# A change to a kernel

A Trainium2 kernel in Tile for eight cores. Each change is traced through the code before it is run; then its result is given, and at the end why.

## The inputs

From the reference program:

~~~python
D_MODEL = 1024
BATCH = 1
SEQ = 512
DEPTH = 2
N_MEM = 256
HEAD_DIM = 64
DSA_HEADS = 6
GDN_HEADS = 6
MEM_HEADS = 4
DSA_W = DSA_HEADS * HEAD_DIM
GDN_W = GDN_HEADS * HEAD_DIM
MEM_W = MEM_HEADS * HEAD_DIM
MIX_W = DSA_W + GDN_W + MEM_W
IDX_HEADS = 8
IDX_DIM = 32
TOPK_MAX = 256
Q_BLOCK = 128
GDN_CHUNK = 64
CONV_WIDTH = 4
NUM_BUCKETS = 32
MAX_DISTANCE = 128
D_FF = 2816
EPS = 1e-6
IN_SPLIT_SIZES = (
    DSA_W, DSA_W, DSA_W,
    IDX_HEADS * IDX_DIM, IDX_DIM, IDX_HEADS,
    GDN_W, GDN_W, GDN_W, GDN_W,
    GDN_HEADS, GDN_HEADS,
    MEM_W,
)
IN_W = sum(IN_SPLIT_SIZES)
kernel_name = 'hybrid_dsa_gdn_memory_macaron'
_drawn_inputs = setup_float32
def setup_float32(seed: int = 0) -> dict:
    key = jax.random.key(0)
    ks = jax.random.split(key, 24)
    nrm = lambda k, shape, scale: jax.random.normal(k, shape, jnp.float32) * scale
    gain = lambda k, shape: 1.0 + 0.05 * jax.random.normal(k, shape, jnp.float32)
    return {
        'x': nrm(ks[0], (BATCH, SEQ, D_MODEL), 1.0),
        'mem': nrm(ks[1], (BATCH, N_MEM, D_MODEL), 1.0),
        'ffn1_norm': gain(ks[2], (DEPTH, D_MODEL)),
        'ffn1_w_gate': nrm(ks[3], (DEPTH, D_MODEL, D_FF), D_MODEL ** -0.5),
        'ffn1_w_up': nrm(ks[4], (DEPTH, D_MODEL, D_FF), D_MODEL ** -0.5),
        'ffn1_w_down': nrm(ks[5], (DEPTH, D_FF, D_MODEL), D_FF ** -0.5),
        'mix_norm': gain(ks[6], (DEPTH, D_MODEL)),
        'w_in': nrm(ks[7], (DEPTH, D_MODEL, IN_W), D_MODEL ** -0.5),
        'dsa_q_norm': gain(ks[8], (DEPTH, HEAD_DIM)),
        'dsa_k_norm': gain(ks[9], (DEPTH, HEAD_DIM)),
        'rel_bias': nrm(ks[10], (NUM_BUCKETS, DSA_HEADS), 0.5),
        'gdn_conv': nrm(ks[11], (DEPTH, CONV_WIDTH, 3 * GDN_W), CONV_WIDTH ** -0.5),
        'gdn_A_log': jnp.log(jax.random.uniform(ks[12], (DEPTH, GDN_HEADS), jnp.float32, 1.0, 16.0)),
        'gdn_dt_bias': nrm(ks[13], (DEPTH, GDN_HEADS), 0.1),
        'gdn_out_norm': gain(ks[14], (DEPTH, HEAD_DIM)),
        'mem_norm': gain(ks[15], (DEPTH, D_MODEL)),
        'w_mem_kv': nrm(ks[16], (DEPTH, D_MODEL, 2 * MEM_W), D_MODEL ** -0.5),
        'mem_q_norm': gain(ks[17], (DEPTH, HEAD_DIM)),
        'mem_k_norm': gain(ks[18], (DEPTH, HEAD_DIM)),
        'w_out': nrm(ks[19], (DEPTH, MIX_W, D_MODEL), MIX_W ** -0.5),
        'ffn2_norm': gain(ks[20], (DEPTH, D_MODEL)),
        'ffn2_w_gate': nrm(ks[21], (DEPTH, D_MODEL, D_FF), D_MODEL ** -0.5),
        'ffn2_w_up': nrm(ks[22], (DEPTH, D_MODEL, D_FF), D_MODEL ** -0.5),
        'ffn2_w_down': nrm(ks[23], (DEPTH, D_FF, D_MODEL), D_FF ** -0.5),
    }
def setup_float32(seed=0):
    import zlib
    import numpy as np
    out = dict(_drawn_inputs(seed))
    spreads = {}
    factors = {'dsa_q_norm': 6.141,
     'dsa_k_norm': 5.895,
     'gdn_dt_bias': 5.069,
     'mem_norm': 7.448,
     'mem_q_norm': 8.0,
     'mem_k_norm': 8.0}
    for name, (base, spread) in spreads.items():
        noise = np.random.default_rng([zlib.crc32(name.encode()), seed]).standard_normal(out[name].shape)
        drawn = base * np.exp(spread * noise) if base else spread * noise
        out[name] = __import__('jax').numpy.asarray(drawn.astype(out[name].dtype))
    for name, factor in factors.items():
        out[name] = (out[name] * factor).astype(out[name].dtype)
    return out
def setup_inputs():
    return {k: jnp.asarray(v).astype(jnp.bfloat16) for k, v in setup_float32(0).items()}
~~~

## The kernel

This version passes the check below. Parts that the changes do not touch are left out, as marked.

~~~python
import math
import numpy as np
import ml_dtypes
import concourse.bass as bass
from concourse import mybir
F32 = mybir.dt.float32
F16 = mybir.dt.float16
BF16 = mybir.dt.bfloat16
I32 = mybir.dt.int32
ACT = mybir.ActivationFunctionType
ALU = mybir.AluOpType
AX = mybir.AxisListType
GROUPS = [list(range(8))]
EPS = 1e-6
ACT_SET = "natural_log_exp_and_others"
CORES = ("core_a", "core_b", "hbm")
NEG = -1e30
DEPTH_LOADS = 3
def input_shard_spec():
    col = (None, None, CORES)
    row = (None, CORES, None)
    return {
        "x": (None, CORES, None),
        "ffn1_w_gate": col, "ffn1_w_up": col, "ffn1_w_down": row,
        "w_mem_kv": col,
        "ffn2_w_gate": col, "ffn2_w_up": col, "ffn2_w_down": row,
    }
def _bucket_line():
    dist = np.arange(0, 512)
    n = np.maximum(dist, 0)
    nf = np.maximum(n, 1).astype(np.float32)
    large = 16 + (np.log(nf / np.float32(16)) / np.float32(math.log(128 / 16)) * np.float32(16)).astype(np.int32)
    large = np.minimum(large, 31)
    return np.where(n < 16, n, large)
def _consts():
# ... lines 36 to 52 left out
    c["m_lt"] = np.tile(np.stack([low, upp], 1)[:, :, None, :], (2, 1, 4, 1)).astype(ml_dtypes.bfloat16)
    c["m_up"] = np.tile(dia, (2, 1)).astype(ml_dtypes.bfloat16)
# ... lines 55 to 76 left out
    own = np.zeros((8, 128, 266), np.float32)
# ... lines 78 to 87 left out
    for nm, parts in PACKS.items():
        c[nm] = np.concatenate([np.ascontiguousarray(c[p]).reshape(128, -1) for p in parts], axis=1)
    return c
PACKS = {
# ... lines 92 to 98 left out
    def __init__(self, ap):
        self.ap = ap
    def __getitem__(self, i):
        return self.ap[i]
def kernel(tc, ins, outs):
    nc = tc.nc
    with tc.sbuf_pool(name="sb", bufs=1) as pool, tc.psum_pool(name="ps", bufs=4) as psum, \
            tc.tile_pool(name="dr", bufs=1, space=bass.MemoryType.DRAM) as dram:
        _body(tc, nc, ins, outs, pool, psum, dram)
def _body(tc, nc, ins, outs, pool, psum, dram):
    V, S, G, PE = nc.vector, nc.scalar, nc.gpsimd, nc.tensor
    def bank(name, shape=None, dt=F32, tag="o"):
        return psum.tile(shape or [128, 512], dt, name=name, tag="ps_" + tag, bufs=4)
# ... lines 112 to 114 left out
        def __enter__(self):
            phases[0] += 1
            self.cm = tc.sbuf_pool(name=f"ph{phases[0]}", bufs=1, reuse_waits="tile")
            self.old = cur[0]
            cur[0] = self.cm.__enter__()
        def __exit__(self, *a):
            cur[0] = self.old
            return self.cm.__exit__(*a)
    def sb(name, shape, dt=F32, tag=None, bufs=None, keep=False):
        return (pool if keep else cur[0]).tile(shape, dt, name=name, tag=tag or name, **({"bufs": bufs} if bufs else {}))
    consts = _consts()
    C = {}
    def load_const(n):
        a = consts[n]
        dt = {np.dtype(np.float32): F32, np.dtype(np.float16): F16}.get(a.dtype, BF16)
        t = (tmp if n == "line" else pool).tile(list(a.shape), dt, name="c_" + n)
        nc.sync.dma_start(out=t[:], in_=nc.inline_tensor(a, name="k_" + n)[:])
        C[n] = t
        o = 0
        for p in PACKS.get(n, ()):
            w = consts[p][0].size
            v = t[:, o:o + w]
            if consts[p].ndim == 3:
                v = v.rearrange("p (a b) -> p a b", b=consts[p].shape[2])
            elif consts[p].ndim == 4:
                v = v.rearrange("p (a b c) -> p a b c", b=consts[p].shape[2], c=consts[p].shape[3])
            C[p] = Sub(v)
            o += w
# ... lines 143 to 145 left out
    pool_sb = sb
    def sb(name, shape, dt=F32, tag=None, bufs=None, keep=False):
        return pool_sb(name, shape, dt, tag, bufs, keep or cur[0] is tmp and building[0])
    building = [True]
    xin = tmp.tile([64, 1024], BF16, name="xin")
    nc.sync.dma_start(out=xin[:], in_=ins["x"][0])
    load_const("idbf")
    grow1 = sb("grow1", [16, 128], BF16)
    nc.sync.dma_start(out=grow1[:], in_=ins["ffn1_norm"][:, :].rearrange("l (k p) -> (l k) p", p=128))
    FW = {}
    flying = []
    gate = [None]
    def sync_dep(a, b):
        tc.add_manual_dep(a, b.name, mybir.DependencyInfo(mybir.DependencyClass.Sync, mybir.DependencyReason.DATA), reason="load order")
    def bulk(out, in_, cut=None):
        n = out.shape[1]
        cut = cut or n
        for o in range(0, n, cut):
            d = nc.sync.dma_start(out=out[:, o:o + cut], in_=in_[:, o:o + cut])
            flying.append(d.ins)
            if len(flying) > DEPTH_LOADS:
                sync_dep(d.ins, flying[-1 - DEPTH_LOADS])
            if gate[0] is not None:
                sync_dep(d.ins, gate[0])
                gate[0] = None
    def load_ffn(l, f):
        wg = sb("wg", [128, 8, 352], BF16, bufs=2, keep=True)
        wu = sb("wu", [128, 8, 352], BF16, bufs=2, keep=True)
        wd = sb("wd", [128, 3, 1024], BF16, bufs=2, keep=True)
        bulk(wg[:], ins[f + "_w_gate"][l].rearrange("(k p) f -> p k f", p=128), 4)
        bulk(wu[:], ins[f + "_w_up"][l].rearrange("(k p) f -> p k f", p=128), 4)
        src = ins[f + "_w_down"][l]
        bulk(wd[:, 0:2, :], src[0:256, :].rearrange("(k p) f -> p k f", p=128), 1)
        bulk(wd[0:96, 2:3, :], src[256:352, :].unsqueeze(1))
        FW[l, f] = (wg, wu, wd)
    MW = {}
    def load_mix(l, late=True):
        w = ins["w_in"][l].rearrange("(k p) f -> p k f", p=128)
        t = {}
        def own(n, a, b):
            t[n] = sb("w_" + n, [128, 8, b - a], BF16, keep=True)
            bulk(t[n][:], w[:, :, a:b], 4)
        own("i", 1152, 1448)
        own("m", 2996, 3252)
        gw = t["g"] = sb("w_g", [128, 8, 194], BF16, keep=True)
        for i, (o, n) in enumerate(((1448, 64), (1832, 64), (2216, 64))):
            bulk(gw[:, :, 64 * i:64 * i + n], w[:, :, bass.ds(head * 64 + o, n)])
        for i, o in enumerate((2984, 2990)):
            bulk(gw[:, :, 192 + i:193 + i], w[:, :, bass.ds(head + o, 1)])
        own("k", 384, 768)
        own("v", 768, 1152)
        own("q", 0, 384)
        own("z", 2600, 2984)
        MW["mix", l] = t
    def load_wo(l):
        wo = MW["mix", l]["o"] = sb("w_o", [128, 8, 1024], BF16, keep=True)
        src = ins["w_out"][l].rearrange("(k p) f -> p k f", p=128)
        bulk(wo[:], src, 2)
    load_ffn(0, "ffn1")
    load_const("line")
    rb = sb("rb", [33, 6], BF16)
    V.memset(rb[:], NEG)
    nc.sync.dma_start(out=rb[0:32, :], in_=ins["rel_bias"][:, :])
    load_const("pk16")
    pid = nc.sync.partition_id()
    head = pid % 6
    grow = sb("grow", [74, 128], BF16)
    for i, n in enumerate(("mix_norm", "ffn2_norm", "mem_norm")):
        nc.sync.dma_start(out=grow[16 * i:16 * i + 16, :], in_=ins[n][:, :].rearrange("l (k p) -> (l k) p", p=128))
    membf = tmp.tile([128, 2, 1024], BF16, name="membf")
    nc.sync.dma_start(out=membf[:], in_=ins["mem"][0].rearrange("(m p) d -> p m d", p=128))
    wkv = sb("wkv", [128, 2, 8, 64], BF16, keep=True)
    for l in range(2):
        nc.sync.dma_start(out=wkv[:, l], in_=ins["w_mem_kv"][l].rearrange("(k p) f -> p k f", p=128))
    load_const("pk32")
    for i, n in enumerate(("dsa_q_norm", "dsa_k_norm", "mem_q_norm", "mem_k_norm", "gdn_out_norm")):
        for d in range(2):
            nc.sync.dma_start(out=grow[48 + 2 * i:50 + 2 * i, 64 * d:64 * d + 64], in_=ins[n][:, :])
    conv = ins["gdn_conv"][:, :, :].rearrange("l j c -> (l j) c")
    for r0, d, o in ((58, 0, 0), (58, 1, 384), (66, 0, 768), (66, 1, 768)):
        nc.sync.dma_start(out=grow[r0:r0 + 8, 64 * d:64 * d + 64], in_=conv[:, bass.ds(head * 64 + o, 64)])
    load_const("pkbf")
    ownt = sb("ownt", [128, 266], F32)
    nc.sync.dma_start(out=ownt[:], in_=nc.inline_tensor(consts["own"], name="k_own")[bass.ds(pid, 1)].rearrange("o p f -> p (o f)"))
    abf = sb("abf", [128, 2, 2], BF16)
    for i, n in enumerate(("gdn_A_log", "gdn_dt_bias")):
        nc.sync.dma_start(out=abf[:, i, :], in_=ins[n][:, bass.ds(head, 1)].rearrange("l o -> o l").partition_broadcast(128))
    ones = sb("ones", [128, 128], BF16)
    V.memset(ones[:], 1.0)
# ... lines 235 to 243 left out
    V.tensor_copy(out=xT[:], in_=px[:])
    pg = bank("pg", [128, 16], BF16)
    PE.transpose(pg[:], grow1[:], C["idbf"][0:16, 0:16])
    V.tensor_copy(out=gain1[:], in_=pg[:])
    def make_gain():
        pg = bank("pg", [128, 74], BF16)
        PE.transpose(pg[:], grow[:], C["idbf"][0:74, 0:74])
        V.tensor_copy(out=gain[:], in_=pg[:])
    def gcol(i, l):
        c = 48 + 2 * i + l
        return gain[:, c:c + 1]
    def ngain(i, l):
        if i == 0:
            return gain1[:, 8 * l:8 * l + 8]
        c = 16 * (i - 1) + 8 * l
        return gain[:, c:c + 8]
    def rsq(out, in_, scale, bias=0.0):
        S.activation(out=out, in_=in_, func=ACT.Ln, scale=scale, bias=epsc[0:in_.shape[0]])
        S.activation(out=out, in_=out, func=ACT.Exp, scale=-0.5, bias=bias)
    def sigmoid(out, in_):
        S.activation(out=out, in_=in_, func=ACT.Exp, scale=-1.0)
        S.activation(out=out, in_=out, func=ACT.Ln, bias=1.0)
        last_sig[0] = S.activation(out=out, in_=out, func=ACT.Exp, scale=-1.0).ins
    last_sig = [None]
    last_out = [None]
    last_y = [None]
    def warm(t, n, after):
        with tc.issue_after(after):
            for i in range(n):
                PE.matmul(t[:].rearrange("p a b -> p (a b)"), lhsT=zer2[:], rhs=C["selq"][:].rearrange("p a b c -> p (a b c)")[:, 0:512],
                          start=fresh[0] is not t, stop=True, skip_group_check=True)
                fresh[0] = t
    fresh = [None]
    last_a = [None]
    last_gu = [None]
    last_ms = [None]
    def norm(t0, n, g, out32=None, out16=None):
        xs = xT[:, :, t0:t0 + n]
        sq = sb("nsq", [128, 8, n], BF16, tag=f"nsq{n}", bufs=1 if n == 64 else 2)
        S.activation(out=sq[:], in_=xs, func=ACT.Square)
        xg = sb("nxg", [128, 8, n], F32, tag="eU" if n == 64 else "nxg", bufs=1 if n == 64 else 2)
        V.tensor_tensor(out=xg[:], in0=xs, in1=g.unsqueeze(2).to_broadcast([128, 8, n]), op=ALU.mult)
        ms = bank("ms")
        for k in range(8):
            last_ms[0] = PE.matmul(ms[:, 0:n], lhsT=ones[:], rhs=sq[:, k, :], start=k == 0, stop=k == 7).ins
        r = sb("nr", [128, n], F32, tag=f"nr{n}", bufs=2)
        rsq(r[:], ms[:, 0:n], 1.0 / 1024)
        rb_ = r[:].unsqueeze(1).to_broadcast([128, 8, n])
        V.tensor_tensor(out=(out32 if out32 is not None else out16), in0=xg[:], in1=rb_, op=ALU.mult)
    def all_gather(dst, src, nm, stream=None):
        with tc.collective(replica_groups=GROUPS, shared_outs=[dst[:]], sems=1, stream=stream) as cc:
            (s,) = cc.sems
            inc = cc.remote_dma_broadcast_einops(dst[:], src, remote_sem=s, repeat="R p f -> S p R f")
            cc.wait_inc(s, inc, acquire=[dst[:]])
    def all_to_all(dst, src, nm, stream=None):
        with tc.collective(replica_groups=GROUPS, shared_outs=[dst[:]], sems=1, stream=stream) as cc:
            (s,) = cc.sems
            inc = cc.remote_dma_broadcast_einops(dst[:], src, remote_sem=s, rearrange="R p S f -> S p R f")
            cc.wait_inc(s, inc, acquire=[dst[:]])
    HB = sb("HB", [128, 2, 8, 256], F16, keep=True)
    def gather_h(half, g):
        hs = sb("hs", [128, 8, 32], F16, bufs=2)
        norm(32 * half, 32, g, out16=hs[:])
        H = Sub(HB[:, half])
        all_gather(H, hs[:].rearrange("p k t -> p (k t)"), "H", stream=f"half{half}")
        return H
# ... lines 310 to 329 left out
    def ffn_mm(half, H, w, mid=None, gu0=None):
        wd = w[2]
        acts = ffn_acts(half, H, w, gu0)
        if mid:
            with tc.issue_after(last_a[0]), tc.issue_after(last_sig[0]), tc.issue_after(last_gu[0]):
                mid()
        Y = sb("Y", [128, 8, 8, 32], F16, bufs=2)
        for dp in range(4):
            y = bank("y", [128, 2, 256])
            for i in range(2):
                d = 2 * dp + i
                for ft, (a, m) in enumerate(acts):
                    PE.matmul(y[:, i, :], lhsT=wd[0:m, ft, d * 128:(d + 1) * 128], rhs=a[0:m], start=ft == 0, stop=ft == 2)
            dst = Y[:, :, 2 * dp:2 * dp + 2, :].rearrange("p s k t -> p k s t")
            src = y[:].rearrange("p k (s t) -> p k s t", s=8)
            if dp % 2:
                V.tensor_scalar(out=dst, in0=src, scalar1=0.5, scalar2=None, op0=ALU.mult)
            else:
                last_y[0] = S.activation(out=dst, in_=src, func=ACT.Copy, scale=0.5).ins
        return Y
    def select_own(half):
        xsel = sb("xsel", [128, 8, 8, 32], F16, bufs=2)
        for k in range(0, 8, 2):
            V.tensor_tensor(out=xsel[:, k:k + 2], in0=xT[:, k:k + 2, 32 * half:32 * half + 32].unsqueeze(2).to_broadcast([128, 2, 8, 32]),
                            in1=ownt[:, 258:266].unsqueeze(1).unsqueeze(3).to_broadcast([128, 2, 8, 32]), op=ALU.mult)
        return xsel
    def last_mm(half, H, w, xsel, gu0=None):
        wd = w[2]
        acts = ffn_acts(half, H, w, gu0)
        Y = sb("Y", [128, 8, 256], F16, tag="Y", bufs=2)
        Yf = Y[:].rearrange("p s f -> p (s f)")
        for a in range(2):
            for h in range(2):
                y = bank("y")
                for ft, (act, m) in enumerate(acts):
                    PE.matmul(y[:], lhsT=act[0:m, 128 * a:128 * a + 128], rhs=wd[0:m, ft, 512 * h:512 * h + 512], start=ft == 0, stop=ft == 2, skip_group_check=True)
                    if ft == 0:
                        for k in range(4):
                            PE.matmul(y[:, 128 * k:128 * k + 128], lhsT=xsel[:, 4 * h + k, 4 * a:4 * a + 4, :].rearrange("p s t -> p (s t)"), rhs=C["id16"][:],
                                      start=False, stop=False, skip_group_check=True)
                o = 1024 * a + 512 * h
                if h:
                    V.tensor_scalar(out=Yf[:, o:o + 512], in0=y[:], scalar1=0.5, scalar2=None, op0=ALU.mult)
                else:
                    S.activation(out=Yf[:, o:o + 512], in_=y[:], func=ACT.Copy, scale=0.5)
        return Y
    def last_send(half, Y):
        Rv = sb("Rv", [128, 8, 256], F16, bufs=2, keep=True)
        all_to_all(Rv, Y[:], "Y", stream=f"half{half}")
        return Rv
    def ffn_send(half, Y):
        Rv = sb("Rv", [128, 8, 256], F16, bufs=2, keep=True)
        all_to_all(Rv, Y[:].rearrange("p s k t -> p s (k t)"), "Y", stream=f"half{half}")
        return Rv
    def ffn_reduce(half, Rv):
        red = bank("red")
        for r in range(8):
            PE.matmul(red[:, 0:256], lhsT=C["id16"][:], rhs=Rv[:, r, :], start=r == 0, stop=r == 7)
        xs = xT[:, :, 32 * half:32 * half + 32]
        V.tensor_tensor(out=xs, in0=xs, in1=red[:, 0:256].rearrange("p (k t) -> p k t", k=8), op=ALU.add)
    memT = sb("memT", [128, 8, 256], BF16)
    rm = sb("rm", [128, 2], F32)
    def mem_common():
        for k2 in range(4):
            pm = bank("pm", [128, 2, 256], BF16)
            for i in range(2):
                for m in range(2):
                    k = 2 * k2 + i
                    PE.transpose(pm[:, i, 128 * m:128 * m + 128], membf[:, m, 128 * k:128 * k + 128], C["idbf"][:])
            V.tensor_copy(out=memT[:, 2 * k2:2 * k2 + 2, :], in_=pm[:])
        msj = sb("msj", [128, 1024], BF16)
        with tc.issue_after(last_y[0]):
            for m in range(2):
                S.activation(out=msj[:], in_=membf[:, m, :], func=ACT.Square, accum_out=rm[:, m:m + 1])
        rsq(rm[:], rm[:], 1.0 / 1024)
    def mem_weights(l):
        gf = sb("gf", [128, 8, 64], F32)
        ghi = sb("ghi", [128, 8, 64], F16)
        glo = sb("glo", [128, 8, 64], F16)
        V.tensor_tensor(out=gf[:], in0=wkv[:, l], in1=ngain(3, l).unsqueeze(2).to_broadcast([128, 8, 64]), op=ALU.mult)
        S.copy(out=ghi[:], in_=gf[:])
        V.tensor_tensor(out=glo[:], in0=gf[:], in1=ghi[:], op=ALU.subtract)
        return ghi, glo
    def mem_prepare(l, ghi, glo):
        p = bank("pkv", [128, 2, 64])
        for m in range(2):
            for i, w in enumerate((ghi, glo)):
                for k in range(8):
                    PE.matmul(p[:, m, :], lhsT=memT[:, k, 128 * m:128 * m + 128], rhs=w[:, k, :], start=i == 0 and k == 0, stop=i == 1 and k == 7)
        kn = sb("kn", [128, 2, 64], F32)
        pay = sb("pay", [128, 384], F16, keep=True)
        kss = sb("kss", [128, 2], F32)
        ksq = sb("ksq", [128, 64], F32)
        V.tensor_tensor(out=kn[:], in0=p[:], in1=rm[:].unsqueeze(2).to_broadcast([128, 2, 64]), op=ALU.mult)
        V.tensor_copy(out=pay[:, 256:384], in_=kn[:].rearrange("p a b -> p (a b)"))
        for m in range(2):
            S.activation(out=ksq[:], in_=kn[:, m, :], func=ACT.Square, accum_out=kss[:, m:m + 1])
        rsq(kss[:], kss[:], 1.0 / 64)
        V.tensor_tensor(out=kn[:], in0=kn[:], in1=kss[:].unsqueeze(2).to_broadcast([128, 2, 64]), op=ALU.mult)
        pt = bank("pt", [64, 256])
        for m in range(2):
            PE.transpose(pt[:, 128 * m:128 * m + 128], kn[:, m, :], C["id32"][:])
        kg = sb("kg", [64, 256], F32)
        S.activation(out=kg[:], in_=pt[:], func=ACT.Copy, scale=gcol(3, l)[0:64])
        V.tensor_copy(out=pay[0:64, 0:256], in_=kg[:])
        V.tensor_tensor(out=pay[64:128, 0:256], in0=kg[:], in1=pay[0:64, 0:256], op=ALU.subtract)
        return pay
    diag = sb("diag", [128, 2, 4, 128], F16)
    diagv = sb("diagv", [64, 2, 4, 64], F16)
# ... lines 439 to 443 left out
    bias = sb("bias", [128, 3, 512], BF16, keep=True)
    lsb = tmp.tile([6, 1024], BF16, name="lsb")
    def make_bias():
        pl = [bank("pl0"), bank("pl1")]
        for i in range(2):
            PE.matmul(pl[i][0:6, :], lhsT=rb[:], rhs=C["line"][:, 512 * i:512 * i + 512], start=True, stop=True)
            S.copy(out=lsb[:, 512 * i:512 * i + 512], in_=pl[i][0:6, :])
        dline = dram.tile([6, 1536], BF16, name="dline")
        nc.sync.dma_start(out=dline[:, bass.ds(64 * pid, 1024)], in_=lsb[:])
        for h in range(6):
            src = dline[h:h + 1, 448:960]
            src = bass.AP(src.tensor, src.offset, [[1, 64], [1, 512]])
            nc.sync.dma_start(out=bias[64 * (h % 2):64 * (h % 2) + 64, h // 2, :], in_=src)
# ... lines 457 to 463 left out
    def make_taps(l):
        for j in range(4):
            c = 58 + 4 * l + j
            V.tensor_scalar(out=diag[:, l, j, :], in0=C["id16"][:], scalar1=gain[:, c:c + 1], scalar2=None, op0=ALU.mult)
            c = 66 + 4 * l + j
            V.tensor_scalar(out=diagv[:, l, j, :], in0=C["id16"][0:64, 0:64], scalar1=gain[0:64, c:c + 1], scalar2=None, op0=ALU.mult)
    def zeros():
        for t in (zer2, Q2):
            G.memset(t[:], 0.0)
        G.memset(pqk[:, 0:4], 0.0)
        G.memset(pv[:, 0:4], 0.0)
        G.memset(lnb[0:64, :], math.log(1 / 8))
        G.memset(lnb[64:128, :], 0.0)
        G.memset(lno[:], math.log(1 / 64))
    def late_constants():
        make_taps(0)
        V.tensor_copy(out=ab32[:], in_=abf[:])
        S.activation(out=nA[:], in_=ab32[:, 0, :], func=ACT.Exp)
        V.tensor_scalar(out=nA[:], in0=nA[:], scalar1=-1.0, scalar2=None, op0=ALU.mult)
        for l in range(2):
            V.tensor_scalar(out=q8[:, l:l + 1], in0=gcol(0, l), scalar1=0.125, scalar2=None, op0=ALU.mult)
            V.tensor_scalar(out=q8[:, 2 + l:3 + l], in0=gcol(2, l), scalar1=0.125, scalar2=None, op0=ALU.mult)
    hh = sb("hh", [128, 8, 64], F16, keep=True)
    hl = sb("hl", [128, 8, 64], F16, keep=True)
    def mix_norm(i, l):
        t = slice(32 * i, 32 * i + 32)
        h32 = sb("h32", [128, 8, 32], F32, bufs=2)
        norm(32 * i, 32, ngain(1, l), out32=h32[:])
        S.copy(out=hh[:, :, t], in_=h32[:])
        V.tensor_tensor(out=hl[:, :, t], in0=h32[:], in1=hh[:, :, t], op=ALU.subtract)
    def mixer(l, pay):
        W = MW["mix", l]
        gw = W["g"]
        def proj(out, wt, c0, n, lo=False):
            for i, h in enumerate((hh, hl) if lo else (hh,)):
                for k in range(8):
                    PE.matmul(out, lhsT=wt[:, k, c0:c0 + n], rhs=h[:, k, :], start=(i == 0 and k == 0), stop=(i == int(lo) and k == 7))
        HM = Sub(HB[:].rearrange("p a r c -> p (a r c)").rearrange("p (r c) -> p r c", r=8))
        all_gather(HM, hh[:].rearrange("p k t -> p (k t)"), "HM")
        HMv = HM[:].rearrange("p r (k t) -> p r k t", k=8)
        pk = bank("pk", [128, 64])
        proj(pk[0:40, :], W["i"], 256, 40, lo=True)
        kst = sb("kst", [96, 64], F16)
        S.copy(out=kst[0:32], in_=pk[0:32])
        V.tensor_copy(out=kst[32:64], in_=pk[0:32])
        V.tensor_tensor(out=kst[64:96], in0=pk[0:32], in1=kst[0:32], op=ALU.subtract)
        KST = sb("KST", [96, 8, 64], F16)
        all_gather(KST, kst[:], "kst", stream="idx")
        MEMKV = sb("MEMKV", [128, 8, 384], F16)
        all_gather(MEMKV, pay[:], "mem", stream="idx")
        pq = bank("pq", [128, 2, 64])
        for j in range(2):
            proj(pq[:, j, :], W["i"], 128 * j, 128, lo=True)
        qhl = sb("qhl", [128, 2, 2, 64], F16)
        S.copy(out=qhl[:, 0], in_=pq[:])
        V.tensor_tensor(out=qhl[:, 1], in0=pq[:], in1=qhl[:, 0], op=ALU.subtract)
        pq2 = bank("pq2", [128, 8, 64])
        for hd in range(4):
            for i in range(2):
                PE.matmul(pq2[0:96, hd::4, :], lhsT=C["selq"][:, hd, i, :], rhs=qhl[:, i], start=i == 0, stop=i == 1)
        qst = sb("qst", [96, 8, 64], F16)
        S.copy(out=qst[:], in_=pq2[0:96])
        wrow = sb("wrow", [40, 64], F32)
        V.tensor_copy(out=wrow[32:40], in_=pk[32:40, :])
        pw = bank("pw")
        PE.transpose(pw[0:64, 0:8], wrow[32:40], C["id32"][32:40, 32:40])
        wcol = sb("wcol", [128, 8], F32)
        for e in range(2):
            V.tensor_copy(out=wcol[64 * e:64 * e + 64, :], in_=pw[0:64, 0:8])
        def head_norm(src, n, bfs, gains, nm):
            sq = sb("hsq" + nm, [128, n], F32)
            S.activation(out=sq[:], in_=src, func=ACT.Square)
            p = bank("hn" + nm)
            PE.matmul(p[:, 0:n], lhsT=C["blk32"][:], rhs=sq[:], start=True, stop=True)
            rsq(sq[:], p[:, 0:n], 1.0)
            raw = sb("hraw" + nm, [128, n], F32)
            for a, b, g in gains:
                S.activation(out=raw[:, a:b], in_=src[:, a:b], func=ACT.Copy, scale=g)
            return raw, sq
        pa = bank("pa", tag="g")
        for k in range(8):
            pa_last = PE.matmul(pa[:], lhsT=gw[:, k, 0:128], rhs=HMv[:, :, k, :], start=k == 0, stop=k == 7)
        S.copy(out=pqk[:, 3:515], in_=pa[:])
        pg_ = bank("pgate", [128, 4, 2], tag="g")
        for p in range(4):
            for k in range(8):
                for e in range(2):
                    PE.matmul(pg_[64 * e:64 * e + 64, p, :], lhsT=HMv[:, 2 * p + e, k, :], rhs=gw[:, k, 192:194], start=k == 0, stop=k == 7)
        acc = sb("acc", [128, 256], F32)
        for h2 in range(4):
            sc = bank("sc", [128, 2, 256])
            for i in range(2):
                for e in range(2):
                    with tc.issue_after(pa_last.ins):
                        PE.matmul(sc[64 * e:64 * e + 64, i, :], lhsT=qst[:, 2 * h2 + i, :], rhs=KST[0:96, :, e::2], start=True, stop=True)
            rl = sb("rl", [128, 2, 256], F32, bufs=4)
# ... lines 560 to 567 left out
        S.activation(out=ga[:], in_=pg_[:, :, 0], func=ACT.Abs, bias=ab32[:, 1, l:l + 1])
        S.activation(out=gr[:], in_=pg_[:, :, 0], func=ACT.Relu, bias=ab32[:, 1, l:l + 1])
        S.activation(out=lb[:], in_=pg_[:, :, 1], func=ACT.Exp, scale=-1.0)
        S.activation(out=ga[:], in_=ga[:], func=ACT.Exp, scale=-1.0)
        S.activation(out=lb[:], in_=lb[:], func=ACT.Ln, bias=1.0)
        S.activation(out=ga[:], in_=ga[:], func=ACT.Ln, bias=1.0)
        cf = sb("cf", [128, 4, 2], F32)
        S.activation(out=cf[:, :, 0], in_=lb[:], func=ACT.Exp, scale=-1.0)
        gg = sb("gg", [128, 4], F32)
        V.tensor_tensor(out=gg[:], in0=ga[:], in1=gr[:], op=ALU.add)
        V.tensor_scalar(out=gg[:], in0=gg[:], scalar1=nA[:, l:l + 1], scalar2=-6e4, op0=ALU.mult, op1=ALU.max)
# ... lines 579 to 583 left out
        for j in range(4):
            PE.matmul(pc[:], lhsT=diag[:, l, j, :], rhs=pqk[:, j:j + 512], start=j == 0, stop=j == 3)
        y2 = sb("y2", [128, 512], F32)
        sigmoid(y2[:], pc[:])
        V.tensor_tensor(out=y2[:], in0=y2[:], in1=pc[:], op=ALU.mult)
        gsq = sb("gsq", [128, 512], BF16)
        gate[0] = S.activation(out=gsq[:], in_=y2[:], func=ACT.Square).ins
        pn = bank("pn", tag="g")
        PE.matmul(pn[:], lhsT=C["blkbf"][:], rhs=gsq[:], start=True, stop=True)
        rr = sb("rr", [128, 512], F32)
        rsq(rr[:], pn[:], 64.0, lnb[:])
        load_wo(l)
        if l == 0:
            load_ffn(0, "ffn2")
            load_ffn(1, "ffn1")
            load_mix(1)
        else:
            load_ffn(1, "ffn2")
        pb = bank("pb", tag="g")
        for k in range(8):
            PE.matmul(pb[0:64, :], lhsT=gw[:, k, 128:192], rhs=HMv[:, :, k, :], start=k == 0, stop=k == 7)
# ... lines 605 to 608 left out
        V.tensor_tensor(out=add[:, 0, :], in0=pgc[:, 0:4], in1=lb[:], op=ALU.subtract)
        V.tensor_scalar(out=add[:, 1, :], in0=pgc[:, 0:4], scalar1=-1.0, scalar2=None, op0=ALU.mult)
        S.activation(out=cf[:, :, 1], in_=add[:, 0, :], func=ACT.Exp)
        cz = sb("cz", [128, 4], F32)
        V.scalar_tensor_tensor(out=cz[:], in0=pgc[:, 4:8], scalar=64.0, in1=add[:, 1, :], op0=ALU.mult, op1=ALU.add)
        S.activation(out=cz[:], in_=cz[:], func=ACT.Exp)
        egl = sb("egl", [128, 4], F32)
        S.activation(out=egl[:], in_=pgc[:, 4:8], func=ACT.Exp, scale=64.0)
# ... lines 617 to 625 left out
        def add_rows(out, e, p, src, i, rhs):
            r = slice(64 * e, 64 * e + 64)
            for h in range(2):
                PE.matmul(out[r], lhsT=src[r, i, h, p:p + 1].to_broadcast([64, 64]), rhs=C[rhs][r, r], start=False, stop=True, skip_group_check=True)
# ... lines 630 to 642 left out
        S.activation(out=eLT[:], in_=pLT[:], func=ACT.Exp)
        eU = sb("eU", [128, 4, 64], F32)
        S.activation(out=eU[:], in_=pU[:], func=ACT.Exp)
        S.copy(out=pv[:, 3:515], in_=pb[0:64, :])
# ... lines 647 to 653 left out
        V.tensor_tensor(out=qk[:], in0=y2[:], in1=rr[:], op=ALU.mult)
        qd = sb("qd", [128, 512], F16)
        G.tensor_copy(out=qd[64:128, :], in_=qk[0:64, :])
        vv = sb("vv", [128, 256], F16)
        V.tensor_tensor(out=vv[:], in0=vth[:], in1=pd[:], op=ALU.mult)
# ... lines 659 to 670 left out
        PP = sb("PP", [128, 2, 4, 64], F16, bufs=2)
        V.scalar_tensor_tensor(out=PP[:].rearrange("p i a b -> p i (a b)"), in0=pKK[:].rearrange("p a b -> p (a b)").unsqueeze(1).to_broadcast([128, 2, 256]),
                               scalar=-1.0, in1=eLT[:].rearrange("p i a b -> p i (a b)"), op0=ALU.mult, op1=ALU.mult)
        X = sb("X", [128, 4, 2, 64], F16, bufs=2)
        V.tensor_tensor(out=X[:, :, 1, :], in0=pkT[:, 0:4, 64:128], in1=cf[:, :, 1].unsqueeze(2).to_broadcast([128, 4, 64]), op=ALU.mult)
        V.tensor_tensor(out=X[:, :, 0, :].rearrange("p (f b) d -> p f b d", f=2), in0=pkT[:, 4:6, :].rearrange("p b (f d) -> p f b d", f=2),
                        in1=cf[:, :, 0].rearrange("p (f b) -> p f b", f=2).unsqueeze(3).to_broadcast([128, 2, 2, 64]), op=ALU.mult)
        AT = sb("AT", [128, 4, 64], F16)
        V.tensor_tensor(out=AT[:], in0=pKQ[:], in1=eU[:], op=ALU.mult)
# ... lines 680 to 686 left out
        S.activation(out=eF[:], in_=pF[:], func=ACT.Exp)
# ... lines 688 to 692 left out
        kv = sb("kv", [128, 576], F16)
# ... lines 694 to 697 left out
        for k in range(8):
            PE.matmul(pv_[0:64, 0:384], lhsT=hh[:, k, :], rhs=W["v"][:, k, :], start=k == 0, stop=k == 7)
        for e in range(2):
            S.activation(out=kv[64 * e:64 * e + 64, 192:576], in_=pv_[0:64, 0:384], func=ACT.Copy, scale=ownt[0:64, 256 + e:257 + e])
        raw, rs = head_norm(pkk[:].rearrange("p a b -> p (a b)"), 192, None, [(0, 192, gcol(1, l))], "k")
        G.tensor_tensor(out=kv[:, 0:192], in0=raw[:], in1=rs[:], op=ALU.mult)
        KVR = sb("KVR", [128, 8, 576], F16)
        all_gather(KVR, kv[:], "kv", stream="kv")
        pqm = bank("pqm", [128, 2, 64])
        for j in range(2):
            proj(pqm[:, j, :], W["m"], 128 * j, 128, lo=True)
        raw, rs = head_norm(pqm[:].rearrange("p a b -> p (a b)"), 128, None, [(0, 128, q8[:, 2 + l:3 + l])], "m")
        qm = sb("qm", [128, 2, 64], F32)
        G.tensor_tensor(out=qm[:].rearrange("p a b -> p (a b)"), in0=raw[:], in1=rs[:], op=ALU.mult)
        for e in range(2):
            ps_ = slice(64 * e, 64 * e + 64)
# ... lines 714 to 719 left out
        raw, rs = head_norm(pqq[:].rearrange("p a b -> p (a b)"), 192, None, [(0, 192, q8[:, l:l + 1])], "q")
        qn = sb("qn", [128, 3, 64], F32)
        G.tensor_tensor(out=qn[:].rearrange("p a b -> p (a b)"), in0=raw[:], in1=rs[:], op=ALU.mult)
# ... lines 723 to 730 left out
        V.tensor_tensor(out=zs[:], in0=zs[:], in1=pz[:], op=ALU.mult)
# ... lines 732 to 734 left out
        for st in range(6):
# ... lines 736 to 745 left out
            if st < 5:
                PP = sb("PP", [128, 2, 4, 64], dt, tag="PP" if dt == F16 else "PPb", bufs=2)
# ... lines 748 to 750 left out
            X = sb("X", [128, 4, 2, 64], F16, bufs=2)
# ... lines 752 to 761 left out
        V.tensor_reduce(out=nmx[:], in_=pl_[:], axis=AX.X, op=ALU.max, negate=True)
# ... lines 763 to 766 left out
        V.reciprocal(out=msum[:], in_=msum[:])
# ... lines 768 to 774 left out
        S.copy(out=PTm[:], in_=pT[:])
# ... lines 776 to 781 left out
        S.copy(out=oT[:, 6:8, :], in_=po[:])
# ... lines 783 to 788 left out
        MT = sb("MT", [128, 4, 64], F16)
        S.activation(out=MT[:], in_=pM[:], func=ACT.Copy, scale=-1.0)
# ... lines 791 to 802 left out
        S.activation(out=QmT[:], in_=pAw[:], func=ACT.Copy, scale=-1.0)
# ... lines 804 to 814 left out
        OT = sb("OT", [64, 4, 2, 64], F16)
        last_ot_s = S.activation(out=OT[:, :, 0, :], in_=pO[0:64], func=ACT.Copy, scale=64.0)
        last_ot = V.tensor_scalar(out=OT[:, :, 1, :], in0=pO[64:128], scalar1=64.0, scalar2=None, op0=ALU.mult)
        OR = sb("OR", [64, 8, 64], F16)
# ... lines 819 to 827 left out
        V.tensor_tensor(out=mg_[:], in0=srt[0:64, :], in1=srt[64:128, ::-1], op=ALU.max)
        thr = sb("thr", [128, 1], F32)
        V.tensor_reduce(out=thr[0:64, :], in_=mg_[:], axis=AX.X, op=ALU.min)
        V.tensor_copy(out=thr[64:128, :], in_=thr[0:64, :])
        mb = sb("mb", [128, 256], BF16)
        V.tensor_scalar(out=mb[:], in0=acc[:], scalar1=thr[:], scalar2=NEG, op0=ALU.is_lt, op1=ALU.mult)
        py = bank("py", [128, 8, 64], tag="g")
        PE.matmul(py[:].rearrange("p a b -> p (a b)"), lhsT=zer2[:], rhs=hh[:].rearrange("p a b -> p (a b)"), start=True, stop=True)
        def out_part(ks):
            for d in range(8):
                for k in ks:
                    last_out[0] = PE.matmul(py[:, d, :], lhsT=W["o"][:, k, 128 * d:128 * d + 128], rhs=oT[:, k, :],
                              start=False, stop=True, skip_group_check=True).ins
# ... lines 841 to 851 left out
        for j in range(3):
            nm = sb("nm", [128, 1], F32, bufs=3)
            V.tensor_reduce(out=nm[:], in_=lgs[j][:], axis=AX.X, op=ALU.max, negate=True)
            P = sb("P", [128, 512], F16, bufs=3)
# ... lines 856 to 860 left out
        for j in range(3):
            P, sm = Ps[j], sms[j]
            V.reciprocal(out=sm[:], in_=sm[:])
            D = sb("D", [128, 128], F16, bufs=3)
# ... lines 865 to 868 left out
            PT = sb("PT", [128, 4, 128], F16, bufs=3)
# ... lines 870 to 880 left out
        S.activation(out=osq[:], in_=ovf, func=ACT.Square)
# ... lines 882 to 902 left out
    def dump(n):
        if dbg is not None:
            t = nc.dram_tensor("dbg_" + n, [128, 8, 64], F32)
            nc.sync.dma_start(out=t[:], in_=xT[:])
    def output_half(i, Rv):
        red = bank("red")
        for r in range(8):
            PE.matmul(red[:, 0:256], lhsT=C["id16"][:], rhs=Rv[:, r, :], start=r == 0, stop=r == 7)
        ob = sb("ob", [128, 256], BF16, bufs=2)
        S.copy(out=ob[:], in_=red[:, 0:256])
        OG = sb("OG", [128, 8, 256], BF16, bufs=2)
        all_gather(OG, ob[:], "OG", stream=f"out{i}")
        dst = outs[0][0].rearrange("(a r h t) d -> h r t a d", a=2, r=4, h=2)[i]
        for r in range(4):
            nc.sync.dma_start(out=dst[r], in_=OG[32 * r:32 * r + 32].rearrange("p (a q) c -> p a (q c)", a=2))
    building[0] = False
    memkv = None
    zeros()
    steps = [("ffn1", 0), ("mix", 0), ("ffn2", 0), ("ffn1", 1), ("mix", 1), ("ffn2", 1)]
    norm_of = {"ffn1": 0, "ffn2": 2}
    H = [gather_h(i, ngain(0, 0)) for i in range(2)]
    gu0 = None
    load_mix(0)
    for n, (kind, l) in enumerate(steps):
        if kind == "mix":
            with phase():
                mixer(l, pay)
            dump(f"b{l}")
            ph = phase()
            ph.__enter__()
            gu0 = bank("gu", [128, 2, 256], tag="g")
            warm(gu0, 2, last_out[0])
            H = [gather_h(i, ngain(2, l)) for i in range(2)]
# ... lines 936 to 941 left out
        if n == 0:
            mw = []
            def mid():
                make_bias()
                make_gain()
                late_constants()
                mw.extend(mem_weights(0))
            R = [ffn_send(i, ffn_mm(i, H[i], FW[l, kind], mid if i else None, gu0=None if i else gu0)) for i in range(2)]
            for i in range(2):
                ffn_reduce(i, R[i])
                mix_norm(i, l)
            mem_common()
            pay = mem_prepare(l, *mw)
        elif nxt is None:
            R0 = last_send(0, last_mm(0, H[0], FW[l, kind], xsel[0], gu0))
            Y1 = last_mm(1, H[1], FW[l, kind], xsel[1])
            output_half(0, R0)
            output_half(1, last_send(1, Y1))
        else:
            for i in range(2):
                R = ffn_send(i, ffn_mm(i, H[i], FW[l, kind], gu0=gu0 if i == 0 and kind == "ffn2" else None))
                if nxt[0] == "mix" and i == 1:
                    make_taps(1)
                    pay = mem_prepare(l, *mem_weights(l))
                ffn_reduce(i, R)
                if nxt[0] == "mix":
                    mix_norm(i, l)
                else:
                    H2.append(gather_h(i, ngain(norm_of[nxt[0]], nxt[1])))
        if nxt and nxt[0] == "mix":
            ph.__exit__(None, None, None)
        H = H2
# ... lines 974 to 976 left out
~~~

## The check

Each version is built for the chip and then run in the instruction-level simulator with its race detector on. The run must end, and the outputs must be finite and agree with the reference within bounds. A version can fail by a data race, a semaphore race, a deadlock, NaN or inf, wrong values, a read of memory that it has not written, or a refusal by the build. The simulator fills memory that was never written with NaN and refuses most reads of bytes that still belong to an earlier tile. Tile gives a tile its slot at its first write; tiles of one tag take their slots in the order in which the code first writes them, while other ready work may be reordered; a deadlock over slots is found when the kernel is built.

## Change 1, to the kernel above

~~~diff
--- before.py
+++ after.py
@@ -152,6 +152,7 @@
     load_const("idbf")
     grow1 = sb("grow1", [16, 128], BF16)
     nc.sync.dma_start(out=grow1[:], in_=ins["ffn1_norm"][:, :].rearrange("l (k p) -> (l k) p", p=128))
+    grow = sb("grow", [74, 128], BF16)
     FW = {}
     flying = []
     gate = [None]
@@ -167,7 +168,6 @@
                 sync_dep(d.ins, flying[-1 - DEPTH_LOADS])
             if gate[0] is not None:
                 sync_dep(d.ins, gate[0])
-                gate[0] = None
     def load_ffn(l, f):
         wg = sb("wg", [128, 8, 352], BF16, bufs=2, keep=True)
         wu = sb("wu", [128, 8, 352], BF16, bufs=2, keep=True)
@@ -179,14 +179,20 @@
         bulk(wd[0:96, 2:3, :], src[256:352, :].unsqueeze(1))
         FW[l, f] = (wg, wu, wd)
     MW = {}
-    def load_mix(l, late=True):
+    def load_mix(l, parts):
         w = ins["w_in"][l].rearrange("(k p) f -> p k f", p=128)
-        t = {}
+        t = MW.setdefault(("mix", l), {})
         def own(n, a, b):
             t[n] = sb("w_" + n, [128, 8, b - a], BF16, keep=True)
             bulk(t[n][:], w[:, :, a:b], 4)
-        own("i", 1152, 1448)
-        own("m", 2996, 3252)
+        if 0 in parts:
+            own("i", 1152, 1448)
+            own("m", 2996, 3252)
+        if 2 in parts:
+            own("q", 0, 384)
+            own("z", 2600, 2984)
+        if 1 not in parts:
+            return
         gw = t["g"] = sb("w_g", [128, 8, 194], BF16, keep=True)
         for i, (o, n) in enumerate(((1448, 64), (1832, 64), (2216, 64))):
             bulk(gw[:, :, 64 * i:64 * i + n], w[:, :, bass.ds(head * 64 + o, n)])
@@ -194,9 +200,6 @@
             bulk(gw[:, :, 192 + i:193 + i], w[:, :, bass.ds(head + o, 1)])
         own("k", 384, 768)
         own("v", 768, 1152)
-        own("q", 0, 384)
-        own("z", 2600, 2984)
-        MW["mix", l] = t
     def load_wo(l):
         wo = MW["mix", l]["o"] = sb("w_o", [128, 8, 1024], BF16, keep=True)
         src = ins["w_out"][l].rearrange("(k p) f -> p k f", p=128)
@@ -209,21 +212,17 @@
     load_const("pk16")
     pid = nc.sync.partition_id()
     head = pid % 6
-    grow = sb("grow", [74, 128], BF16)
-    for i, n in enumerate(("mix_norm", "ffn2_norm", "mem_norm")):
-        nc.sync.dma_start(out=grow[16 * i:16 * i + 16, :], in_=ins[n][:, :].rearrange("l (k p) -> (l k) p", p=128))
     membf = tmp.tile([128, 2, 1024], BF16, name="membf")
     nc.sync.dma_start(out=membf[:], in_=ins["mem"][0].rearrange("(m p) d -> p m d", p=128))
     wkv = sb("wkv", [128, 2, 8, 64], BF16, keep=True)
     for l in range(2):
         nc.sync.dma_start(out=wkv[:, l], in_=ins["w_mem_kv"][l].rearrange("(k p) f -> p k f", p=128))
     load_const("pk32")
-    for i, n in enumerate(("dsa_q_norm", "dsa_k_norm", "mem_q_norm", "mem_k_norm", "gdn_out_norm")):
-        for d in range(2):
-            nc.sync.dma_start(out=grow[48 + 2 * i:50 + 2 * i, 64 * d:64 * d + 64], in_=ins[n][:, :])
+    load_mix(0, (0,))
     conv = ins["gdn_conv"][:, :, :].rearrange("l j c -> (l j) c")
-    for r0, d, o in ((58, 0, 0), (58, 1, 384), (66, 0, 768), (66, 1, 768)):
-        nc.sync.dma_start(out=grow[r0:r0 + 8, 64 * d:64 * d + 64], in_=conv[:, bass.ds(head * 64 + o, 64)])
+    for r0, d, n, o in ((58, 0, 1, 0), (58, 1, 1, 384), (66, 0, 2, 768)):
+        nc.sync.dma_start(out=grow[r0:r0 + 8, 64 * d:64 * d + 64 * n].rearrange("p (a b) -> p a b", a=n),
+                          in_=conv[:, bass.ds(head * 64 + o, 64)].unsqueeze(1).to_broadcast([8, n, 64]))
     load_const("pkbf")
     ownt = sb("ownt", [128, 266], F32)
     nc.sync.dma_start(out=ownt[:], in_=nc.inline_tensor(consts["own"], name="k_own")[bass.ds(pid, 1)].rearrange("o p f -> p (o f)"))
@@ -245,6 +244,12 @@
     pg = bank("pg", [128, 16], BF16)
     PE.transpose(pg[:], grow1[:], C["idbf"][0:16, 0:16])
     V.tensor_copy(out=gain1[:], in_=pg[:])
+    def load_gains():
+        with tc.issue_after(last_rsq[0]):
+            for i, n in enumerate(("mix_norm", "ffn2_norm", "mem_norm")):
+                nc.scalar.dma_start(out=grow[16 * i:16 * i + 16, :], in_=ins[n][:, :].rearrange("l (k p) -> (l k) p", p=128))
+            for i, n in enumerate(("dsa_q_norm", "dsa_k_norm", "mem_q_norm", "mem_k_norm", "gdn_out_norm")):
+                nc.scalar.dma_start(out=grow[48 + 2 * i:50 + 2 * i, :].rearrange("p (a b) -> p a b", a=2), in_=ins[n][:, :].unsqueeze(1).to_broadcast([2, 2, 64]))
     def make_gain():
         pg = bank("pg", [128, 74], BF16)
         PE.transpose(pg[:], grow[:], C["idbf"][0:74, 0:74])
@@ -259,12 +264,13 @@
         return gain[:, c:c + 8]
     def rsq(out, in_, scale, bias=0.0):
         S.activation(out=out, in_=in_, func=ACT.Ln, scale=scale, bias=epsc[0:in_.shape[0]])
-        S.activation(out=out, in_=out, func=ACT.Exp, scale=-0.5, bias=bias)
+        last_rsq[0] = S.activation(out=out, in_=out, func=ACT.Exp, scale=-0.5, bias=bias).ins
     def sigmoid(out, in_):
         S.activation(out=out, in_=in_, func=ACT.Exp, scale=-1.0)
         S.activation(out=out, in_=out, func=ACT.Ln, bias=1.0)
         last_sig[0] = S.activation(out=out, in_=out, func=ACT.Exp, scale=-1.0).ins
     last_sig = [None]
+    last_rsq = [None]
     last_out = [None]
     last_y = [None]
     def warm(t, n, after):
@@ -277,6 +283,7 @@
     last_a = [None]
     last_gu = [None]
     last_ms = [None]
+    last_pay = [None]
     def norm(t0, n, g, out32=None, out16=None):
         xs = xT[:, :, t0:t0 + n]
         sq = sb("nsq", [128, 8, n], BF16, tag=f"nsq{n}", bufs=1 if n == 64 else 2)
@@ -404,8 +411,8 @@
         rsq(rm[:], rm[:], 1.0 / 1024)
     def mem_weights(l):
         gf = sb("gf", [128, 8, 64], F32)
-        ghi = sb("ghi", [128, 8, 64], F16)
-        glo = sb("glo", [128, 8, 64], F16)
+        ghi = sb("ghi", [128, 8, 64], F16, keep=True)
+        glo = sb("glo", [128, 8, 64], F16, keep=True)
         V.tensor_tensor(out=gf[:], in0=wkv[:, l], in1=ngain(3, l).unsqueeze(2).to_broadcast([128, 8, 64]), op=ALU.mult)
         S.copy(out=ghi[:], in_=gf[:])
         V.tensor_tensor(out=glo[:], in0=gf[:], in1=ghi[:], op=ALU.subtract)
@@ -426,13 +433,15 @@
             S.activation(out=ksq[:], in_=kn[:, m, :], func=ACT.Square, accum_out=kss[:, m:m + 1])
         rsq(kss[:], kss[:], 1.0 / 64)
         V.tensor_tensor(out=kn[:], in0=kn[:], in1=kss[:].unsqueeze(2).to_broadcast([128, 2, 64]), op=ALU.mult)
+        return kn, pay
+    def mem_finish(l, kn, pay):
         pt = bank("pt", [64, 256])
         for m in range(2):
             PE.transpose(pt[:, 128 * m:128 * m + 128], kn[:, m, :], C["id32"][:])
         kg = sb("kg", [64, 256], F32)
         S.activation(out=kg[:], in_=pt[:], func=ACT.Copy, scale=gcol(3, l)[0:64])
         V.tensor_copy(out=pay[0:64, 0:256], in_=kg[:])
-        V.tensor_tensor(out=pay[64:128, 0:256], in0=kg[:], in1=pay[0:64, 0:256], op=ALU.subtract)
+        last_pay[0] = V.tensor_tensor(out=pay[64:128, 0:256], in0=kg[:], in1=pay[0:64, 0:256], op=ALU.subtract).ins
         return pay
     diag = sb("diag", [128, 2, 4, 128], F16)
     diagv = sb("diagv", [64, 2, 4, 64], F16)
@@ -491,7 +500,7 @@
         norm(32 * i, 32, ngain(1, l), out32=h32[:])
         S.copy(out=hh[:, :, t], in_=h32[:])
         V.tensor_tensor(out=hl[:, :, t], in0=h32[:], in1=hh[:, :, t], op=ALU.subtract)
-    def mixer(l, pay):
+    def mixer(l, pay, pay1):
         W = MW["mix", l]
         gw = W["g"]
         def proj(out, wt, c0, n, lo=False):
@@ -509,8 +518,6 @@
         V.tensor_tensor(out=kst[64:96], in0=pk[0:32], in1=kst[0:32], op=ALU.subtract)
         KST = sb("KST", [96, 8, 64], F16)
         all_gather(KST, kst[:], "kst", stream="idx")
-        MEMKV = sb("MEMKV", [128, 8, 384], F16)
-        all_gather(MEMKV, pay[:], "mem", stream="idx")
         pq = bank("pq", [128, 2, 64])
         for j in range(2):
             proj(pq[:, j, :], W["i"], 128 * j, 128, lo=True)
@@ -529,7 +536,9 @@
         PE.transpose(pw[0:64, 0:8], wrow[32:40], C["id32"][32:40, 32:40])
         wcol = sb("wcol", [128, 8], F32)
         for e in range(2):
-            V.tensor_copy(out=wcol[64 * e:64 * e + 64, :], in_=pw[0:64, 0:8])
+            last_wcol = V.tensor_copy(out=wcol[64 * e:64 * e + 64, :], in_=pw[0:64, 0:8]).ins
+        if pay:
+            kn_pay = pay()
         def head_norm(src, n, bfs, gains, nm):
             sq = sb("hsq" + nm, [128, n], F32)
             S.activation(out=sq[:], in_=src, func=ACT.Square)
@@ -549,6 +558,20 @@
             for k in range(8):
                 for e in range(2):
                     PE.matmul(pg_[64 * e:64 * e + 64, p, :], lhsT=HMv[:, 2 * p + e, k, :], rhs=gw[:, k, 192:194], start=k == 0, stop=k == 7)
+        MEMKV = sb("MEMKV", [128, 8, 384], F16)
+        if pay:
+            with tc.issue_after(pa_last.ins):
+                pay_ = mem_finish(l, *kn_pay)
+        else:
+            pay_ = pay1
+        all_gather(MEMKV, pay_[:], "mem", stream="idx")
+        if l == 0:
+            gate[0] = last_wcol
+            load_mix(0, (2,))
+            load_wo(0)
+            load_ffn(0, "ffn2")
+            load_ffn(1, "ffn1")
+            load_mix(1, (0, 1, 2))
         acc = sb("acc", [128, 256], F32)
         for h2 in range(4):
             sc = bank("sc", [128, 2, 256])
@@ -587,18 +610,11 @@
         sigmoid(y2[:], pc[:])
         V.tensor_tensor(out=y2[:], in0=y2[:], in1=pc[:], op=ALU.mult)
         gsq = sb("gsq", [128, 512], BF16)
-        gate[0] = S.activation(out=gsq[:], in_=y2[:], func=ACT.Square).ins
+        S.activation(out=gsq[:], in_=y2[:], func=ACT.Square).ins
         pn = bank("pn", tag="g")
         PE.matmul(pn[:], lhsT=C["blkbf"][:], rhs=gsq[:], start=True, stop=True)
         rr = sb("rr", [128, 512], F32)
         rsq(rr[:], pn[:], 64.0, lnb[:])
-        load_wo(l)
-        if l == 0:
-            load_ffn(0, "ffn2")
-            load_ffn(1, "ffn1")
-            load_mix(1)
-        else:
-            load_ffn(1, "ffn2")
         pb = bank("pb", tag="g")
         for k in range(8):
             PE.matmul(pb[0:64, :], lhsT=gw[:, k, 128:192], rhs=HMv[:, :, k, :], start=k == 0, stop=k == 7)
@@ -700,9 +716,13 @@
         for e in range(2):
             S.activation(out=kv[64 * e:64 * e + 64, 192:576], in_=pv_[0:64, 0:384], func=ACT.Copy, scale=ownt[0:64, 256 + e:257 + e])
         raw, rs = head_norm(pkk[:].rearrange("p a b -> p (a b)"), 192, None, [(0, 192, gcol(1, l))], "k")
-        G.tensor_tensor(out=kv[:, 0:192], in0=raw[:], in1=rs[:], op=ALU.mult)
+        last_kv = G.tensor_tensor(out=kv[:, 0:192], in0=raw[:], in1=rs[:], op=ALU.mult).ins
         KVR = sb("KVR", [128, 8, 576], F16)
         all_gather(KVR, kv[:], "kv", stream="kv")
+        if l:
+            gate[0] = last_kv
+            load_wo(1)
+            load_ffn(1, "ffn2")
         pqm = bank("pqm", [128, 2, 64])
         for j in range(2):
             proj(pqm[:, j, :], W["m"], 128 * j, 128, lo=True)
@@ -916,17 +936,18 @@
         for r in range(4):
             nc.sync.dma_start(out=dst[r], in_=OG[32 * r:32 * r + 32].rearrange("p (a q) c -> p a (q c)", a=2))
     building[0] = False
-    memkv = None
+    pay1 = None
     zeros()
     steps = [("ffn1", 0), ("mix", 0), ("ffn2", 0), ("ffn1", 1), ("mix", 1), ("ffn2", 1)]
     norm_of = {"ffn1": 0, "ffn2": 2}
     H = [gather_h(i, ngain(0, 0)) for i in range(2)]
     gu0 = None
-    load_mix(0)
+    load_gains()
+    load_mix(0, (1,))
     for n, (kind, l) in enumerate(steps):
         if kind == "mix":
             with phase():
-                mixer(l, pay)
+                mixer(l, pay, pay1)
             dump(f"b{l}")
             ph = phase()
             ph.__enter__()
@@ -950,8 +971,9 @@
             for i in range(2):
                 ffn_reduce(i, R[i])
                 mix_norm(i, l)
-            mem_common()
-            pay = mem_prepare(l, *mw)
+                if i == 0:
+                    mem_common()
+            pay = lambda: mem_prepare(0, *mw)
         elif nxt is None:
             R0 = last_send(0, last_mm(0, H[0], FW[l, kind], xsel[0], gu0))
             Y1 = last_mm(1, H[1], FW[l, kind], xsel[1])
@@ -962,7 +984,8 @@
                 R = ffn_send(i, ffn_mm(i, H[i], FW[l, kind], gu0=gu0 if i == 0 and kind == "ffn2" else None))
                 if nxt[0] == "mix" and i == 1:
                     make_taps(1)
-                    pay = mem_prepare(l, *mem_weights(l))
+                    pay1 = mem_finish(1, *mem_prepare(1, *mem_weights(l)))
+                    pay = None
                 ffn_reduce(i, R)
                 if nxt[0] == "mix":
                     mix_norm(i, l)
~~~

### Trace

1. Hunks in order.
- `grow` is allocated earlier.
- `bulk` keeps `gate[0]`.
- `load_mix` is split: part 0 = i, m; part 2 = q, z; part 1 = g, k, v.
- Part 0 loads early, and the conv rows are written by three DMAs.
- `load_gains` writes rows 0-57 of `grow` from the scalar queue; `last_rsq` and `last_pay` are new.
- `ghi` and `glo` become `keep=True`.
- `mem_prepare` is cut, and `mem_finish` does transpose, gain and the key part of `pay`.
- The mixer calls `pay()`, moves the MEMKV gather after `pg_`, and moves the weight loads behind `last_wcol` (l=0) or `last_kv` (l=1).
- The main loop moves `mem_common` and defers layer 0's `mem_prepare`.

2. Is each row of `grow` written before `make_gain` transposes 74 rows? The three norms fill 0:16, 16:32, 32:48. For i=0, 2, 4 the small gains fill 48:50, 52:54, 56:58, each 128 columns as two copies of 64. Conv fills 58:66 columns 0:64 (n=1), 58:66 columns 64:128 (n=1) and 66:74 columns 0:128 (n=2, source broadcast to [8, 2, 64]). That covers 74×128 with the former contents. A repeated source is permitted by the Trainium skill's DMA page, which objects only to repeated destinations. SP and ACT both issue plain copies, which that page allows. The rows are disjoint, and Tile's tracked RAW dependency makes `PE.transpose(pg[:], grow[:], ...)` wait for every writer.

3. Is `load_gains()` traced before the first reader of `gain`? It follows the two `gather_h(i, ngain(0, 0))` calls, which read `gain1`. `make_gain()` sits in `mid`, inside step n=0, later still. `last_rsq[0]` holds the Exp of the second norm, which does not read `grow`, so the NoSync edge on the ACT queue points backward. No cycle.

4. Weights of layer 0: does each exist before its read? `load_mix(0, (0,))` creates `MW["mix", 0]` by `setdefault` with i and m; part 0 does not need `head`, which is set anyway. `load_mix(0, (1,))` adds g, k, v to the same dict. In the mixer, `proj(pk[0:40, :], W["i"], ...)` and the `gw` matmuls use present keys. `load_mix(0, (2,))` and `load_wo(0)` are traced before the `acc` block, and q, z and o are read far below (`pqq`, `pz`, `out_part`). `W` is the same dict object, so the keys appear in it. For l=1, `load_mix(1, (0, 1, 2))` passes the `if 1 not in parts` return and fills all seven; `load_wo(1)` adds o.

5. Can layer 1's loads overwrite layer 0's weights, since `load_mix(1, ...)` is written before `pqm`, the v matmuls and `pb`? Tags `w_m`, `w_v`, `w_g` have one slot. Tile's release for a tile depends on all its accessors, including those traced later, so w_m's second load waits for `pqm` and w_g's for `pb`. On the sync queue the order is q0, z0, o0, ffn2(0), ffn1(1), then i1, m1, q1, z1, g1, k1, v1. The first group needs only free slots: `wg` with two slots holds ffn1(0) and ffn2(0), and ffn1(1) takes the slot of ffn1(0), whose matmuls are finished by data flow. i1 waits for `pk`/`pq`, m1 for `pqm`, q1 for `pqq`, z1 for `pz`. Each is a layer-0 reader, and everything it loads is ahead of the blocked DMA. The printed lines show no sync DMA in the rest of the mixer that stands behind the block and feeds it.

6. The persistent gate: does any gated load feed its own gate? At l=0 the gate is `last_wcol`, from `pw` ← `wrow` ← `pk` ← `W["i"]`, loaded ungated while `gate[0]` was None. All later bulks of layer 0 depend on that finished copy. At l=1 it is `last_kv`, from `pkk`, `W["k"]` and norm data; `W["k"]` of layer 1 carries the old gate. The bulks behind `last_kv` are `w_o` and ffn2(1), neither read before it. The chain `flying[-1 - DEPTH_LOADS]` always points three DMAs back: for entry 10 it is entry 7. The graph stays acyclic.

7. The deferred memory work: does it read closed tiles? `pay = lambda: mem_prepare(0, *mw)` runs after `ph.__exit__`. It reads `memT` and `rm` (made while building, so in the lasting pool) and `ghi`/`glo`, which would have died with the phase but are now keep. `mem_common` still reads `membf` inside step n=0, before the exit. `kn`, `kss`, `ksq`, `kg` belong to the mixer phase and are used inside it. Layer 1's `ghi` takes the single slot after layer 0's matmuls.

8. Is `pay` complete when sent? Columns 256:384 are written on 128 partitions in `mem_prepare`; columns 0:256 on partitions 0:64 and 64:128 in `mem_finish`. `all_gather(MEMKV, pay_[:], ...)` is traced after both. At l=1, `pay = None` and `pay1` comes from step n=3 with l=1, so `pay_ = pay1`. The keep slot of the second `pay` waits for the first gather. Stream "idx" still runs kst, then mem, on all cores alike.

9. PSUM slots: tag o is written in order pk, pq, pq2, pw, pkv, pt, then `sc`. pkv is the fifth and needs one of the four slots free, for example pk's; pk's readers are `kst`, `wrow` and the subtraction, none behind pkv. pt needs another one free, for example pq's, by the `qhl` reads. pt's PE transposes carry an edge to `pa_last`, already traced in tag g and needing only the HM gather and `gw`. `sc` carries that edge too. No slot waits on a later tile.

10. Operands: `pay[64:128]` from `kg` and `pay[0:64]` has both inputs in quadrant 0, so the Vector hang clause about differing input quadrants does not apply. `PE.transpose` of `kn` writes F32 into PSUM, and ACT reads it with a per-partition scale. No Pool access to PSUM is added.

11. Space: `ghi` and `glo` add 2 × 1024 bytes to the lasting pool; the mixer phase gains kn 512, kg 1024, ksq 256 and kss 8 bytes before padding. The full total cannot be formed because `_consts` and many mixer lines are left out. This remains the residual risk, with unseen sync DMAs and tags in the left-out lines.

12. Weighing: nothing traced leads to a fault. The riskiest new access is `mem_prepare` reading `ghi`/`glo` after the first phase closes, closed by `ghi = sb("ghi", [128, 8, 64], F16, keep=True)` and its twin. Should the forecast fail, space or a slot cycle is the likeliest place; the forecast is a pass.

Verdict before the run: it passes the check (chance of passing: 85 in 100).

### Result

The version passed the check.

## Why change 1 passed

A near version deadlocked:

~~~text
concourse.bass_interp.DeadlockException: Deadlock detected!
Core 0, ins I-634, BassTilePoolBoundary (release boundary of pool ph1) from kernel.py::122 deadlocked waiting for instruction I-746, InstMatmult from kernel.py::422 to complete in instruction I-634
Core 0, ins I-634, BassTilePoolBoundary (release boundary of pool ph1) from kernel.py::122 deadlocked waiting for instruction I-734, InstMatmult from kernel.py::422 to complete in instruction I-634
Core 0, ins I-634, BassTilePoolBoundary (release boundary of pool ph1) from kernels/tile_
~~~

From that version to this one (the hunks that bear on the fault; 16 others are left out):

~~~diff
--- before.py
+++ after.py
@@ -409,6 +412,6 @@
     def mem_weights(l):
         gf = sb("gf", [128, 8, 64], F32)
-        ghi = sb("ghi", [128, 8, 64], F16)
-        glo = sb("glo", [128, 8, 64], F16)
+        ghi = sb("ghi", [128, 8, 64], F16, keep=True)
+        glo = sb("glo", [128, 8, 64], F16, keep=True)
         V.tensor_tensor(out=gf[:], in0=wkv[:, l], in1=ngain(3, l).unsqueeze(2).to_broadcast([128, 8, 64]), op=ALU.mult)
         S.copy(out=ghi[:], in_=gf[:])
~~~

The riskiest place is the deferred `pay = lambda: mem_prepare(0, *mw)`. `mem_weights(0)` runs in `mid`, with `building[0]` already False, so plain `sb` tiles go to the open phase pool. `ph.__exit__` then closes that pool, and only afterwards does the mixer call `pay()`, whose matmuls read `rhs=w[:, k, :]`, that is `ghi` and `glo`. The version holds because both tiles are made with `keep=True` and live in `pool`, which outlasts the phases. `memT` and `rm` were made while `building[0]` was True.

The near version has `ghi` and `glo` without `keep=True`. Its message names the release boundary of pool ph1, I-634, waiting for I-734 and I-746, both `InstMatmult` from line 422. The hunk header puts `def mem_weights(l):` on line 409, and counting on from there line 422 is the `PE.matmul` of `mem_prepare`, which reads the two tiles. The deciding rule comes from the message, and agrees with the rule that a release depends on all accessors of its tile: a pool's release waits for every accessor, so accessors traced behind the boundary close a cycle when they depend on work of a later pool that itself waits for that release. The lines that open ph1 are left out, but `phases[0]` numbers the phases as they are opened, and the first phase that the printed loop closes is the one of step n=0. No run shows `keep=True` as the sole edit (not run), because the diff changes other lines as well.

On a chip. No chip run of this version is shown, and a pass in the simulator leaves that open.

The trace in hindsight. The forecast was right. Step 7 decided it: it saw that `ghi` and `glo` "would have died with the phase but are now keep", which is the near version's fault.

Step 9 says `pa_last` is "needing only the HM gather and `gw`"; `pa` also needs one of the four slots of tag g. Step 7 says `kn`, `kss`, `ksq`, `kg` "belong to the mixer phase"; that holds for layer 0, while for layer 1 they are made in the feed-forward phase at n=3 and used up there, harmlessly.

Step 2 lists only i=0, 2, 4 of the small gains, so its listed rows do not yet cover all 74; i=1 and 3 fill 50:52 and 54:56, and with them the cover of `grow` is complete. The byte counts and the load order recount correctly. Steps 5 and 11 rested partly on left-out lines; the pass settles their doubts about slot cycles and space, for the build and the simulator.

To carry over. When a change defers work past the close of a phase pool, list every tile that the deferred code reads and check that each was made in a pool that outlives the phase.
